# A change to a kernel

A Trainium2 kernel in Tile. Each change is traced through the code before it is run; then its result is given, and at the end why.

## The inputs

From the reference program:

~~~python
D_MODEL = 2048
BATCH = 1
SEQ = 512
DEPTH = 1
DEC_BATCH = 8
DEC_SEQ = 4
PAST_LEN = 2048
PAGE_SIZE = 128
A_HEADS = 8
A_KV_HEADS = 4
A_HEAD_DIM = 128
A_WIDTH = A_HEADS * A_HEAD_DIM
A_KV_WIDTH = A_KV_HEADS * A_HEAD_DIM
IDX_HEADS = 16
IDX_DIM = 64
TOPK_MAX = 256
Q_BLOCK = 128
ROPE_THETA = 10000.0
CHUNK = 128
B_GROUPS = 8
B_GROUP_DIM = 128
B_WIDTH = B_GROUPS * B_GROUP_DIM
N_MEM = 256
M_HEADS = 4
M_HEAD_DIM = 256
M_WIDTH = M_HEADS * M_HEAD_DIM
EPS = 1e-6
SPLIT_SIZES = (A_WIDTH, A_KV_WIDTH, A_KV_WIDTH, IDX_HEADS * IDX_DIM, IDX_DIM, IDX_HEADS, A_WIDTH,
               B_WIDTH, B_WIDTH, B_WIDTH,
               M_WIDTH, M_WIDTH,
               D_MODEL, D_MODEL, D_MODEL)
D_IN = sum(SPLIT_SIZES)
kernel_name = "hybrid_dsa_chunkmlp_memxattn_step"
_gather_rows = jax.vmap(lambda rows, idx: rows[idx])
_first_inputs = setup_inputs
_narrow_inputs = setup_inputs
~~~

The reference program's inputs, by name, type and shape:

~~~text
x_prompt: float32 [1, 512, 2048]
x_sample: float32 [8, 4, 2048]
cache_k: float32 [160, 128, 4, 128]
cache_v: float32 [160, 128, 4, 128]
cache_kidx: float32 [160, 128, 64]
cache_mem_k: float32 [8, 256, 4, 256]
cache_mem_v: float32 [8, 256, 4, 256]
page_table: int32 [8, 16]
mem_prompt: float32 [1, 256, 2048]
g_pre: float32 [2048]
w_in: float32 [2048, 15440]
g_q: float32 [128]
g_k: float32 [128]
g_mq: float32 [256]
g_mk: float32 [256]
g_mem: float32 [2048]
w_mem_kv: float32 [2048, 2048]
g_sgu: float32 [1024]
w_s: float32 [8, 128, 128]
b_s: float32 [8, 128]
w_pa: float32 [1024, 2048]
w_pb: float32 [1024, 2048]
w_pc: float32 [1024, 2048]
w_out: float32 [2048, 2048]
~~~

## The kernel

This version passes the check below. Parts that the changes do not touch are left out, as marked.

~~~python
from collections import deque
from contextlib import ExitStack
import concourse.bass as bass
import concourse.tile as tile
from concourse import mybir
from concourse._compat import with_exitstack
F32 = mybir.dt.float32
F32R = mybir.dt.float32r
BF16 = mybir.dt.bfloat16
I32 = mybir.dt.int32
U32 = mybir.dt.uint32
AF = mybir.ActivationFunctionType
OP = mybir.AluOpType
AX = mybir.AxisListType
PSUM = bass.MemoryType.PSUM
DRAM = bass.MemoryType.DRAM
D = 2048
KT = 16
TP = 512
NS = 32
T = TP + NS
TH = T // 2
EPS = 1e-6
MASKED = -2.0e38
TAKEN = -3.0e38
SA = 128.0 ** -0.5
SC = 256.0 ** -0.5
PW = 512
NRAW = 6
NW = 4
# ... lines 31 to 36 stand in the diff
C_AG, C_BU, C_BV, C_BG, C_CQ, C_CG, C_RA, C_RB, C_RC = (
    3152, 4176, 5200, 6224, 7248, 8272, 9296, 11344, 13392)
class Engine:
    def __init__(self, flow, engine, key):
        self.flow, self.engine, self.key = flow, engine, key
    def __getattr__(self, op):
        f = getattr(self.engine, op)
        def call(*args, **kwargs):
            r = f(*args, **kwargs)
            self.flow.enter(self.key, op, args, kwargs)
            return r
        return call
class Flow:
# ... lines 50 to 56 stand in the diff
        seen = self.tags.setdefault(tn.tag, [])
        n = bufs or tn.bufs or tn.tag_meta.bufs
        if len(seen) >= n:
            self.ready[tn.name] = self.used.get(seen[-n], 0.0)
        seen.append(tn.name)
        return ap
    def sooner(self, a, b, margin):
        now = self.t["pe"]
        return max(self.t[a], now) + margin <= max(self.t[b], now)
    def due(self, *aps):
        return max(self.ready.get(a.tensor.name, 0.0) for a in aps) + SLACK
    def enter(self, key, op, args, kwargs):
        aps = []
        for x in list(args) + list(kwargs.values()):
            if isinstance(x, bass.AP):
                aps.append(x)
            elif isinstance(x, bass.IndirectOffsetOnAxis):
                aps.append(x.ap)
        out = kwargs.get("out", args[0] if args else None)
        outs = [a for a in (out, kwargs.get("accum_out")) if isinstance(a, bass.AP)]
        ins = [a for a in aps if not any(a is o for o in outs)]
# ... lines 78 to 88 stand in the diff
        for a in ins:
            m = 1
            for d in a.shape[1:]:
                m *= d
            if key != "pe":
                n = max(n, m)
        if key == "pe":
            if op == "transpose":
                c = 0.109
            elif ins[0].dtype == F32R:
                c = n / 2400 + 0.003 if n >= 192 or ins[0].shape[-1] <= 32 else 0.213
            else:
                c = max(n / 600, 0.213) / (4 if kwargs.get("tile_position") else 1)
        elif "dma" in op:
            size = 4 * n * out.shape[0]
            self.t[key] = start + (1.1 if key == "pool" else 0.1)
            start += 1.7 if key == "pool" else 1.0
            self.t["dma"] = max(start, self.t["dma"]) + size / 360e3
            end = self.t["dma"] + 1.0
            for a in aps:
                self.used[a.tensor.name] = max(self.used.get(a.tensor.name, 0.0), end)
            for a in outs:
                self.ready[a.tensor.name] = end
                self.by[a.tensor.name] = "dma"
            return
        elif key == "act":
            c = n / 1200 + (0.19 if "accum_out" in kwargs else 0.09)
            func = args[2] if op == "activation" else None
            if func in (AF.Exp, AF.Sigmoid) and func != self.table:
# ... lines 118 to 124 stand in the diff
        end = start + c
        self.log(key, op, start, end)
        self.t[key] = end
        for a in aps:
            self.used[a.tensor.name] = max(self.used.get(a.tensor.name, 0.0), end)
# ... lines 130 to 135 stand in the diff
        w = s[1]
        return w is None or (w() if callable(w) else w <= self.t["pe"] + 0.05)
    def _step(self, s):
        try:
            s[1] = next(s[0])
            return True
        except StopIteration:
            return False
    def run(self, main, side):
        side = [[g, None] for g in side]
        main = [main, None]
        while main or side:
            moved = False
            for s in list(side):
                n = 0
                while n < 6 and self._awake(s):
# ... lines 152 to 168 left out
def decoder_step(
    ctx: ExitStack, tc: tile.TileContext,
    x_prompt, x_sample, cache_k, cache_v, cache_kidx, cache_mem_k, cache_mem_v, page_table,
    mem_prompt, g_pre, w_in, g_q, g_k, g_mq, g_mk, g_mem, w_mem_kv, g_sgu, w_s, b_s,
# ... lines 173 to 175 left out
):
    nc = tc.nc
    flow = Flow()
    V, S, G, PE, SP = (Engine(flow, e, k) for e, k in (
        (nc.vector, "dve"), (nc.scalar, "act"), (nc.gpsimd, "pool"), (nc.tensor, "pe"), (nc.sync, "sp")))
    due = flow.due
    xp = x_prompt.rearrange("b s d -> (b s) d")
    xs = x_sample.rearrange("b t d -> (b t) d")
    mem = mem_prompt.rearrange("b s d -> (b s) d")
    yp = y_prompt.rearrange("b s d -> (b s) d")
    ys = y_sample.rearrange("b t d -> (b t) d")
    consts = ctx.enter_context(tc.tile_pool(name="consts", bufs=1))
# ... lines 188 to 190 left out
    zp = ctx.enter_context(tc.tile_pool(name="zp", bufs=2, space=PSUM))
    sp = ctx.enter_context(tc.tile_pool(name="sp", bufs=1, space=PSUM))
    dram = ctx.enter_context(tc.tile_pool(name="dram", bufs=1, space=DRAM))
# ... lines 194 to 208 left out
    oa_d = scratch("oa_d", [1024, T])
    oc_d = scratch("oc_d", [1024, T])
    ga_d = scratch("ga_d", [1024, T])
    gb_d = scratch("gb_d", [1024, T])
    gc_d = scratch("gc_d", [1024, T])
# ... lines 214 to 217 left out
    def sm(shape, name, dt=F32, bufs=None):
        return flow.tile(small, shape, dt, name, bufs=bufs)
    def psum_tile(tag):
        return flow.tile(sp, [128, 512], F32, tag, bufs=2 if tag == "pa" else 1)
    def psum(tag):
        t = psum_tile(tag)
        yield due(t)
        return t
    def bcast(dst, src_ap, n, parts=128):
        SP.dma_start(dst, bass.AP(tensor=src_ap.tensor, offset=src_ap.offset, ap=[[0, parts], [1, n]]))
    ident = consts.tile([128, 128], F32, name="ident")
    warm = consts.tile([128, 1], F32, name="warm")
    G.memset(warm, 0.0)
    S.activation(warm, warm, AF.Identity, scale=1.0)
    G.memset(ident, 0.0)
    G.affine_select(out=ident, in_=ident, pattern=[[-1, 128]], compare_op=OP.not_equal,
                    fill=1.0, base=0, channel_multiplier=1)
    junks = deque(consts.tile([128, 256], BF16, name="junk_v%d" % i) for i in range(4))
# ... lines 236 to 245 stand in the diff
        v, i, y, t = (sm([128, 8], name + x, dt, bufs=2)[:p, :w]
                      for x, dt in (("v", F32), ("i", I32), ("y", F32), ("t", F32)))
        V.tensor_scalar(v, ss, 1.0 / n, EPS, op0=OP.mult, op1=OP.add)
        V.tensor_scalar(i, v.bitcast(I32), 1, None, op0=OP.logical_shift_right)
        V.tensor_scalar(i, i, -1.0, 1597463007.0, op0=OP.mult, op1=OP.add)
        cur = i.bitcast(F32)
        for _ in range(3):
            V.tensor_mul(t, cur, cur)
# ... lines 254 to 257 left out
    def split_from(hi, lo, src):
        S.copy(hi, src)
        V.tensor_sub(lo, src, hi)
    def mm3(out, a, b, start=True, stop=True):
        PE.matmul(out, a[0], b[0], start=start, stop=False)
        PE.matmul(out, a[0], b[1], start=False, stop=False)
        PE.matmul(out, a[1], b[0], start=False, stop=stop)
    def tr(out, in_):
        p = in_.shape[0]
        PE.transpose(out, in_, ident[:p, :p])
# ... lines 268 to 270 left out
    class Weights:
# ... lines 272 to 284 left out
        def stream(self):
            i = 0
            while i < len(self.parts):
                while self.loaded < min(i + NRAW, len(self.parts)):
# ... lines 289 to 293 left out
                pool = ep if i < len(mem_units) * 16 and i % 2 else wp
                hi, lo = (flow.tile(pool, [128, PW], F32R, x, bufs=4)[:, :n] for x in ("whi", "wlo"))
                S.copy(hi, raw)
                (G if flow.sooner("pool", "dve", PM) else V).tensor_sub(lo, raw, hi)
# ... lines 298 to 318 left out
    def columns(w, c0, m, kts, rhs, done, cond=None):
# ... lines 320 to 322 left out
        def emit(z, h, hl):
            for kk in range(n):
                kt = h * n + kk
                xh, xl = rhs(kt)
                for wt, xt in ((0, 0), (0, 1), (1, 0)):
                    for a in range(2):
                        PE.matmul(z[:m, a, :TH], hl[wt][:, kk, :], (xh, xl)[xt][:, a * TH:(a + 1) * TH],
                                  start=(kt == 0 and wt + xt == 0), stop=(kt == kts - 1 and wt == 1))
                if kk % 2 == 1:
                    yield
# ... lines 333 to 338 stand in the diff
    gB = ep.tile([128, D], F32, name="gB")
    flags = {}
    def have(*names):
        return lambda: all(n in flags for n in names)
    def xin():
        return flow.tile(ep, [128, D], F32, "xin", bufs=2)
    def sumsq_rows(src, n, p):
        jk = flow.tile(ep, [128, D], BF16, "junk", bufs=1)
        ss = sm([128, 1], "ss")
        S.activation(jk[:p], src, AF.Square, accum_out=ss[:p])
        return ss[:p]
    def early_stream():
        rows = []
        for t in range(2):
            mt = xin()
            for q in range(2):
                cs = slice(q * 1024, (q + 1) * 1024)
                SP.dma_start(mt[:, cs], mem[t * 128:(t + 1) * 128, cs])
            rows.append(mt)
        for _ in range(NRAW):
# ... lines 359 to 362 left out
        yield due(grows)
        tr(gps[:, :18], grows)
        V.tensor_copy(gT, gps[:, :18])
        tags = ("pa", "pa", "pp", "ps")
        n = 0
        for q in range(4):
            for t in range(2):
                yield due(rows[t])
                tp = yield from psum(tags[n % 4])
                n += 1
                for kk in range(4):
                    kt = q * 4 + kk
                    tr(tp[:, kk * 128:(kk + 1) * 128], rows[t][:, kt * 128:(kt + 1) * 128])
                yield due(tp)
                for m in range(2):
                    for kk in range(4):
# ... lines 379 to 382 left out
                        if m == 0:
                            S.activation(hi, src, AF.Identity, scale=gcol)
                        else:
                            V.scalar_tensor_tensor(lo, src, gcol, hi, op0=OP.mult, op1=OP.subtract)
            flags["mem%d" % q] = 1
        for t in range(2):
            ss = sumsq_rows(rows[t], D, 128)
            flags["memrs%d" % t] = rsqrt(ss, D, 128, 1, "mrs%d" % t)
        flags["mem"] = 1
# ... lines 392 to 409 left out
        for t in range(5):
# ... lines 411 to 413 left out
            for q in range(4):
                yield due(xt)
                tp = yield from psum(tags[n % 4])
                n += 1
                for kk in range(4):
                    kt = q * 4 + kk
                    tr(tp[:, kk * 128:kk * 128 + p], xt[:p, kt * 128:(kt + 1) * 128])
                yield due(tp)
                src = tp.rearrange("p (k t) -> p k t", k=4)[:, :, :p]
                split_from(hT[0][:, q * 4:q * 4 + 4, t * 128:t * 128 + p],
                           hT[1][:, q * 4:q * 4 + 4, t * 128:t * 128 + p], src)
            fetch(t + 2)
        flags["h"] = 1
    def h_rhs(kt):
        return hT[0][:, kt, :], hT[1][:, kt, :]
    def mem_unit(c):
# ... lines 430 to 432 left out
        def emit(z, h, hl):
            for kk in range(n):
                kt = h * n + kk
                while "mem%d" % (kt // 4) not in flags:
                    yield have("mem%d" % (kt // 4))
# ... lines 438 to 441 left out
        def done(z):
            mos = []
            for t in range(2):
                mo = flow.tile(ep, [128, 512], F32, "mo", bufs=3)
                S.activation(mo, z[:, t, :], AF.Identity, scale=flags["memrs%d" % t])
                mos.append(mo)
            for t in range(2):
                mo = mos[t]
                if c < 2:
                    ss = sm([128, 2], "ss2")
# ... lines 452 to 465 left out
        return Unit(parts, emit, done, after=have("mem"))
# ... lines 467 to 471 left out
    def keep_z(job, m=128):
        def done(z):
            zc = flow.tile(mpool["z"], [128, T], F32, "zc", bufs=NZ)
            S.copy(halves(zc[:m]), z[:m])
            live[0] += 1
            jobs.append(job(zc))
        return done
    def r_done(n, f):
        def done(z):
            sg = flow.tile(mpool["r"], [128, T], F32, "rz", bufs=1)
            S.activation(halves(sg), z, AF.Sigmoid)
            SP.dma_start(r_d[n][f * 128:(f + 1) * 128, :], sg)
        return done
    def in_unit(c0, job, m=128):
        return columns(w_in, c0, m, KT, h_rhs, keep_z(job, m), zfree)
    r_units = deque(columns(w_in, c0 + f * 128, 128, KT, h_rhs, r_done(n, f))
                    for n, c0 in (("b", C_RB), ("c", C_RC), ("a", C_RA)) for f in range(KT))
    mem_units = [mem_unit(c) for c in range(4)]
    in_units = []
    JOB = {}
    def late(name, *a):
        return lambda zc: JOB[name](zc, *a)
    def with_r(unit, n=1):
        in_units.append(unit)
        for _ in range(n):
            if r_units:
                in_units.append(r_units.popleft())
    first = in_unit(C_AQI, late("qi", 0))
    first.cond = lambda: zfree() and "h" in flags
    in_units.append(first)
    for m in range(1, 8):
        in_units.append(in_unit(C_AQI + m * 128, late("qi", m)))
    in_units.append(in_unit(C_AKI, late("ki"), 80))
    for g in range(4):
        in_units.append(in_unit(C_AK + g * 128, late("k", g)))
        with_r(in_unit(C_AV + g * 128, late("v", g)))
        in_units.append(in_unit(C_AQ + 2 * g * 128, late("q", 2 * g)))
        with_r(in_unit(C_AQ + (2 * g + 1) * 128, late("q", 2 * g + 1)))
    for g in range(8):
        with_r(in_unit(C_BV + g * 128, late("bv", g)), g % 2)
# ... lines 512 to 526 stand in the diff
    o_parts = {}
    mT = []
    mstate = {}
    def o_rhs(n):
        return lambda k: o_parts[n, k]
    def merge_done(n, f):
        def done(z):
            mstate["evac"](n, f, z)
        return done
    merge_units = []
    for n, w in (("b", w_pb), ("c", w_pc), ("a", w_pa)):
        for f in range(KT):
            u = columns(w, f * 128, 128, 8, o_rhs(n), merge_done(n, f))
            u.cond = (lambda n: lambda: (n, 7) in o_parts)(n)
            merge_units.append(u)
    out_units = [columns(w_out, f * 128, 128, KT, lambda k: (mT[0][:, k, :], mT[1][:, k, :]),
                         (lambda f: lambda z: mstate["out"](f, z))(f)) for f in range(KT)]
    weights.add(mem_units + in_units + tail_units + merge_units + out_units)
    wstream = weights.stream()
    class Until:
        def __init__(self, gen):
            self.gen, self.wait, self.over = gen, None, False
        def phase(self, limit):
            while not self.over and not limit():
# ... lines 551 to 566 left out
    flow.run(phase_main(mem_units, "mem"), [early_stream(), ws.phase(lambda: "mem" in ended)])
    early.close()
    side = ExitStack()
    def pool(name):
        return side.enter_context(tc.tile_pool(name=name, bufs=1))
# ... lines 572 to 575 left out
        return flow.tile(tpool, [128, T], dt, name, tag="tp", bufs=4)
    def KK(name="kk", dt=F32R, n=512):
        return flow.tile(kpool, [128, T], dt, name, tag="kk", bufs=8)[:, :n]
    def PT(name="pt", dt=F32):
        return flow.tile(apool, [128, 512], dt, name, tag="pt", bufs=4)
    def PH(name="ph", dt=F32R):
        return flow.tile(apool, [128, 512], dt, name, tag="ph", bufs=4)
# ... lines 583 to 590 left out
    def v4(ap, a=4):
        return ap[:, :512].rearrange("p (a b) -> p a b", a=a)
# ... lines 593 to 610 left out
    def rope_rows(src, blk, cos, sin, p):
        sw = TP_("sw")
        for b in range(p // blk):
            o, i = b * blk, (b ^ 1) * blk
            S.copy(sw[o:o + blk], src[i:i + blk])
        V.tensor_mul(src[:p], src[:p], cos[:p])
        G.tensor_mul(sw[:p], sw[:p], sin[:p])
        yield due(sw)
        V.tensor_add(src[:p], src[:p], sw[:p])
    def sample_tr(src, n=128):
        tp = yield from psum("pp")
        tr(tp[:NS, :n], src[:n, TP:])
        yield due(tp)
        o = sm([NS, 128], "orow2", bufs=3)
        S.copy(o[:, :n], tp[:NS, :n])
        yield due(o)
        return o[:, :n]
    def prompt_tr(src, n=128):
        tp = yield from psum("pp")
        for t in range(4):
            tr(tp[:, t * n:(t + 1) * n], src[:n, t * 128:(t + 1) * 128])
        yield due(tp)
        return tp[:, :4 * n].rearrange("p (t c) -> p t c", t=4)
    def job_qi(zc, m):
# ... lines 635 to 639 left out
        if m == 7:
            flags["qi"] = 1
    def job_ki(zc):
        yield due(zc)
        wi = TP_("wi")
        S.activation(wi[:16], zc[64:80], AF.Identity, scale=0.03125)
        yield from rope_rows(zc, 32, tab["cosi"], tab["sini"], 64)
        V.tensor_copy(zc[64:128], zc[:64])
        split_from(kih, kil, zc)
        tp = yield from psum("pp")
        for t in range(4):
            tr(tp[:, t * 16:(t + 1) * 16], wi[:16, t * 128:(t + 1) * 128])
        tr(tp[:NS, 64:80], wi[:16, TP:])
# ... lines 653 to 657 left out
        flags["ki"] = 1
        tp = yield from prompt_tr(zc, 64)
        o = TP_("orow")
        ov = o[:, :256].rearrange("p (t c) -> p t c", t=4)
        S.copy(ov, tp)
# ... lines 663 to 667 left out
    def rope_table(g):
# ... lines 669 to 672 left out
        gb = sm([128, 128], "gb128", bufs=1)
        bcast(gb, g, 128)
        yield due(cs, gb)
        for k, (i, o) in enumerate(((0, 0), (1, 64), (0, 64), (1, 0))):
            V.tensor_mul(t[:, k], cs[:, i], gb[:, None, o:o + 64].to_broadcast([128, 4, 64]))
        return t
    def norm_rope(zc, tb):
        tp = yield from prompt_tr(zc)
        y = v4(TP_("y"))
        S.copy(y, tp)
        ss = sm([128, 4], "ss4", bufs=2)
        for t in range(4):
            S.activation(junk_a, y[:, t, :], AF.Square, accum_out=ss[:, t:t + 1])
# ... lines 686 to 689 left out
        o, u = v4(TP_("yo")), v4(TP_("yu"))
        V.tensor_mul(o[:, :, :64], y[:, :, :64], tb[:, 0])
        V.tensor_mul(u[:, :, :64], y[:, :, 64:], tb[:, 1])
        G.tensor_mul(u[:, :, 64:], y[:, :, :64], tb[:, 3])
# ... lines 694 to 712 left out
    def job_v(zc, g):
# ... lines 714 to 717 left out
        tp = yield from prompt_tr(zc)
        live[0] -= 1
        o = v4(TP_("vrow"))
        S.copy(o, tp)
# ... lines 722 to 724 left out
    def job_q(zc, h):
# ... lines 726 to 731 left out
        if h % 2:
            flags["kvq%d" % (h // 2)] = 1
    def job_cq(zc, h, dt):
# ... lines 735 to 737 left out
        tp = yield from prompt_tr(zc)
        for t in range(4):
            S.activation(junk_a, tp[:, t, :], AF.Square, accum_out=ssc[dt][:, t:t + 1])
        SP.dma_start(cq_d[(2 * h + dt) * 128:(2 * h + dt + 1) * 128, :], zc[:, :TP])
        live[0] -= 1
        if dt:
            ss = sm([128, 4], "ssc", bufs=1)
# ... lines 745 to 747 left out
            flags["cq%d" % h] = 1
    ssc = [K1([128, 4], "ssc%d" % i) for i in range(2)]
    def job_bv(zc, g):
        yield due(zc)
        gc = slice(g * 128, (g + 1) * 128)
        o2 = yield from sample_tr(zc)
        SP.dma_start(bv_d[TP:, gc], o2)
        S.activation(junk_a[:NS], o2, AF.Square, accum_out=ssq[:NS, 4, g:g + 1])
        tp = yield from prompt_tr(zc)
        live[0] -= 1
        o = v4(TP_("bvrow"))
        S.copy(o, tp)
        for t in range(4):
            S.activation(junk_a, o[:, t, :], AF.Square, accum_out=ssq[:, t, g:g + 1])
        yield due(o)
        SP.dma_start(bvd[:, :, gc], o)
        if g == 7:
            flags["bv"] = 1
    mix = {}
    def job_bu(zc, g):
        yield due(zc)
        yield have("mix%d" % g)
# ... lines 770 to 773 left out
    def silu_times(zc, o, dst):
        sg = TP_("sg")
        S.activation(sg, zc, AF.Sigmoid)
        V.tensor_mul(o, o, zc)
        yield due(sg)
        V.tensor_mul(o, o, sg)
        live[0] -= 1
        yield due(o)
        SP.dma_start(dst, o)
    def job_bg(zc, g):
# ... lines 784 to 791 stand in the diff
        yield due(zc, o)
        yield from silu_times(zc, o, g_d[rows, :])
    JOB.update(qi=job_qi, ki=job_ki, k=job_k, v=job_v, q=job_q, cq=job_cq, bv=job_bv, bu=job_bu, bg=job_bg,
               gate=job_gate)
    def post_stream():
        t = RP("itab")
        for i, n in enumerate(("cosi", "sini")):
            tab[n] = t[:, i * T:(i + 1) * T]
            SP.dma_start(tab[n], rope_tab_i[i])
        while True:
# ... lines 802 to 804 left out
            yield from jobs.popleft()
    rope_tab_i = rope_tab.rearrange("a t c -> a (t c)")[:2].rearrange("a (p t) -> a p t", p=128)
    def page_rows():
        ptb = sm([128, 8], "ptb", I32, 1)
        for b in range(8):
            SP.dma_start(ptb[:, b:b + 1], bass.AP(tensor=page_table.tensor, offset=page_table.offset + 16 * b,
                                                  ap=[[1, 16], [0, 8], [1, 1]]))
        yield due(ptb)
        pio = sm([128, 1], "pio", I32, 1)
        G.iota(pio, pattern=[[0, 1]], base=0, channel_multiplier=1)
        V.tensor_scalar(pio, pio, 7, None, op0=OP.bitwise_and)
        piof = sm([128, 1], "piof", bufs=1)
        V.tensor_scalar(piof, pio, 4.0, None, op0=OP.mult)
        ptf = sm([128, 8], "ptf", bufs=1)
        V.tensor_scalar(ptf, ptb, 32.0, piof, op0=OP.mult, op1=OP.add)
        idx = sm([128, 4, 8], "kgi", U32, 1)
# ... lines 821 to 824 left out
    def sample_index():
# ... lines 826 to 829 left out
        def fetch(n):
            if n < len(order):
                c, pr = order[n]
                kg = TS("kg")
                for e in range(2):
                    G.indirect_dma_start(out=kg[:, e * 256:(e + 1) * 256], out_offset=None, in_=kidx_rows,
# ... lines 836 to 838 left out
        wz = sm([128, 4, NS], "wz", bufs=1)
        G.memset(wz, 1.0)
        G.affine_select(out=wz, in_=wz, pattern=[[128, 4], [-16, NS]], compare_op=OP.is_ge, fill=0.0,
                        base=0, channel_multiplier=1)
        G.affine_select(out=wz, in_=wz, pattern=[[-128, 4], [16, NS]], compare_op=OP.is_ge, fill=0.0,
                        base=15, channel_multiplier=-1)
        nb = sm([NS, NS], "nb", bufs=1)
        G.memset(nb, 0.0)
        G.affine_select(out=nb, in_=nb, pattern=[[-4, 8], [-1, 4]], compare_op=OP.is_ge, fill=MASKED,
                        base=0, channel_multiplier=1)
        G.affine_select(out=nb, in_=nb, pattern=[[4, 8], [0, 4]], compare_op=OP.is_ge, fill=MASKED,
                        base=3, channel_multiplier=-1)
        for n in range(4):
            fetch(n)
        yield have("qi", "ki")
        qs0 = PT("qs0").rearrange("p (j t) -> p j t", j=16)
        for e in range(2):
            SP.dma_start(qs0[e * 64:(e + 1) * 64], qsv[:, :, TP:])
        wcol = sm([128, 4], "wcol", bufs=1)
# ... lines 858 to 860 left out
        for hf in range(2):
            ph = slice(hf * 64, hf * 64 + 64)
            for bq in range(2):
                qz = v4(PT("qz"))
# ... lines 865 to 868 left out
                pair = v4(KK()), v4(KK())
                split_from(pair[0], pair[1], qz)
# ... lines 871 to 873 left out
        V.tensor_mul(wz, wz, wcol[:, :, None].to_broadcast([128, 4, NS]))
        split_from(wzh, wzl, wz)
        scv = sc[:, :2048].rearrange("q (p c s r) -> q c r s p", c=4, s=2, r=2)
        def weigh(acc, dots, n, pr):
            rh, rl = PH("rh")[:, :n], PH("rl")[:, :n]
            S.activation(rh, dots, AF.Relu)
# ... lines 880 to 882 left out
        for n, (c, pr) in enumerate(order):
            if pr == 0:
                acc = yield from psum("ps")
            kg = got.pop(n)
            yield due(kg)
            tp = yield from psum("pa")
            for s in range(4):
                tr(tp[:, s * 128:(s + 1) * 128], kg[:, s * 128:(s + 1) * 128])
            yield due(tp)
            fetch(n + 4)
            kh, kl = PH("kh"), PH("kl")
            split_from(kh, kl, tp)
            yield due(kl)
            dots = yield from psum("pa")
# ... lines 897 to 903 left out
            if pr == 3:
                yield due(acc)
                for r in range(2):
                    S.copy(scv[:, c, r], acc[:NS, r * 256:(r + 1) * 256].rearrange("q (s p) -> q s p", s=2))
        acc = yield from psum("ps")
        for pr in range(4):
            dots = yield from psum("pa")
# ... lines 911 to 917 left out
        flags["sidx"] = 1
    def prompt_index():
        G.memset(selb[0], 0.0)
        G.affine_select(out=selb[0], in_=selb[0], pattern=[[-1, 128]], compare_op=OP.is_ge, fill=-1e30,
                        base=0, channel_multiplier=1)
# ... lines 923 to 932 left out
        for n, (blk, j0) in enumerate(order):
# ... lines 934 to 960 left out
            if j0 == 12:
                G.affine_select(out=acc[:, blk * 128:], in_=acc[:, blk * 128:], pattern=[[-1, 128]],
                                compare_op=OP.is_ge, fill=MASKED, base=0, channel_multiplier=1)
# ... lines 964 to 981 left out
    def softmax_rows(p_ap, mx, scale):
# ... lines 983 to 988 left out
        S.activation(p_ap, p_ap, AF.Exp, bias=nm, scale=scale, accum_out=s_)
        ri = sm([128, 1], "ri")
        V.reciprocal(ri, s_)
        V.tensor_scalar(p_ap, p_ap, ri, None, op0=OP.mult)
    def attend(g):
        yield have("kvq%d" % g, "sel1", "sel2", "sel3")
        raws = []
        for d, c in ((k_d, g), (q_d, 2 * g), (q_d, 2 * g + 1), (v_d, g)):
            raw = v4(PT("araw"))
            SP.dma_start(raw, rows4(d)[:, :, c * 128:(c + 1) * 128])
            raws.append(raw)
        parts = []
        for raw in raws:
            yield due(raw)
            if raw is not raws[3]:
                tp = yield from psum("pa")
                for t in range(4):
                    tr(tp[:, t * 128:(t + 1) * 128], raw[:, t, :])
                yield due(tp)
                raw = v4(tp)
            hl = KK(), KK()
            split_from(v4(hl[0]), v4(hl[1]), raw)
            parts.append(hl)
        kk, qq, vv = parts[0], parts[1:3], parts[3]
        yield due(vv[1])
        for blk in range(4):
# ... lines 1015 to 1017 left out
            for r in range(2):
                s = yield from psum("pa")
                mm3(s[:, :nk], [x[:, cols] for x in qq[r]], [x[:, :nk] for x in kk])
                ss.append(s)
            pts = []
            for r in range(2):
                yield due(ss[r])
                pt = PT()
                mx = sm([128, 1], "mx")
                V.tensor_tensor_reduce(pt[:, :nk], ss[r][:, :nk], selb[blk], 1.0, TAKEN, OP.add, OP.max, mx)
                softmax_rows(pt[:, :nk], mx, SA)
                pts.append(pt)
            yield due(*pts)
            pT = {}
            for k0 in range(0, blk + 1, 2):
                n = min(2, blk + 1 - k0)
                tp = yield from psum("pa")
                for kb in range(n):
                    for r in range(2):
                        tr(tp[:, kb * 256 + r * 128:kb * 256 + (r + 1) * 128],
                           pts[r][:, (k0 + kb) * 128:(k0 + kb + 1) * 128])
                yield due(tp)
                ph, pl = PH(), PH()
                split_from(ph[:, :n * 256], pl[:, :n * 256], tp[:, :n * 256])
# ... lines 1042 to 1044 left out
            o = yield from psum("pa")
# ... lines 1046 to 1050 left out
            S.copy(ot, o[:, :256])
            yield due(ot)
            SP.dma_start(oa_d.rearrange("(h d) t -> d h t", d=128)[:, 2 * g:2 * g + 2, cols],
                         ot.rearrange("p (r q) -> p r q", r=2))
        flags["att%d" % g] = 1
    def mem_attend(h):
        raws = []
        for d in (mk_d, mv_d):
            raw = PT("mraw")
            SP.dma_start(raw.rearrange("p (t c) -> p t c", t=2),
                         d.rearrange("(t p) c -> p t c", p=128)[:, :, h * 256:(h + 1) * 256])
            raws.append(raw)
        yield have("cq%d" % h)
        cqr = PT("cqraw"), PT("cqraw")
# ... lines 1065 to 1067 left out
        for dt in range(2):
# ... lines 1069 to 1071 left out
            S.activation(hl[0], cqr[dt], AF.Identity, scale=gcol)
            V.scalar_tensor_tensor(hl[1], cqr[dt], gcol, hl[0], op0=OP.mult, op1=OP.subtract)
            cq.append(hl)
        yield due(*raws)
        tp = yield from psum("pa")
        for dt in range(2):
            for t in range(2):
                tr(tp[:, (dt * 2 + t) * 128:(dt * 2 + t + 1) * 128],
                   raws[0][:, t * 256 + dt * 128:t * 256 + (dt + 1) * 128])
        mv = KK(), KK()
        split_from(mv[0], mv[1], raws[1])
        yield due(tp)
        mk = KK(), KK()
        split_from(mk[0], mk[1], tp)
        yield due(mk[1], cq[1][1])
        for b2 in range(2):
            s = yield from psum("pa")
# ... lines 1089 to 1094 left out
            pt = PT()
            S.copy(pt, s)
            mx = sm([128, 2], "mx2", bufs=2)
# ... lines 1098 to 1102 left out
            tp = yield from psum("pa")
            for mt in range(2):
                for bb in range(2):
                    tr(tp[:, mt * 256 + bb * 128:mt * 256 + (bb + 1) * 128],
                       pt[:, bb * 256 + mt * 128:bb * 256 + (mt + 1) * 128])
            yield due(tp)
            ph, pl = PH(), PH()
            split_from(ph, pl, tp)
            yield due(pl)
            o = yield from psum("pa")
            for dt in range(2):
                for mt in range(2):
                    mm3(o[:, dt * 256:(dt + 1) * 256],
                        [x[:, mt * 256 + dt * 128:mt * 256 + (dt + 1) * 128] for x in mv],
                        [x[:, mt * 256:(mt + 1) * 256] for x in (ph, pl)], start=mt == 0, stop=mt == 1)
            yield due(o)
            ots = OT(), OT()
            for dt in range(2):
                S.copy(ots[dt], o[:, dt * 256:(dt + 1) * 256])
# ... lines 1122 to 1128 stand in the diff
        bcast(bs_b.rearrange("p g c -> p (g c)"), b_s, 1024)
        vrs = sm([128, 8], "vrs", bufs=1)
        yield have("bv")
        yield due(ssq)
        for p, t0, t1 in ((128, 0, 4), (NS, 4, 5)):
            ss = sm([128, 4], "ssb", bufs=1)
# ... lines 1135 to 1186 stand in the diff
                         bs_b[:, g, None, :].to_broadcast([128, 4, 128]))
            V.tensor_add(out[:, 512:].rearrange("p (n q) -> p n q", n=8),
                         s2[:, :NS].rearrange("p (n q) -> p n q", n=8),
                         bs_b[:, g, None, :4].to_broadcast([128, 8, 4]))
            mix[g] = out
            flags["mix%d" % g] = 1
# ... lines 1193 to 1203 stand in the diff
        for r in range(32):
            m8 = sm([NS, 8], "m8s", bufs=2)
            V.max(out=m8, in_=sc)
            yield idle(A1)
            V.max_index(out=sidx[:, r * 8:(r + 1) * 8], in_max=m8, in_values=sc)
            yield idle(A1)
            V.match_replace(out=sc, in_to_replace=m8, in_values=sc, imm_value=TAKEN)
            yield idle(A1)
        s6 = [t[:NS, i * 256:(i + 1) * 256] for t in (TS("loc"), TS("loc"), TS("loc")) for i in range(2)]
        pgf, off, row, eq, pgu = s6[0], s6[1], s6[2], s6[3], s6[4].bitcast(U32)
        V.tensor_scalar(pgu, sidx, 7, None, op0=OP.logical_shift_right)
        V.tensor_scalar(sidx, sidx, 127, None, op0=OP.bitwise_and)
        V.tensor_copy(pgf, pgu)
        V.tensor_copy(off, sidx)
        ptq = sm([NS, 16], "ptq", I32, 1)
        SP.dma_start(ptq, bass.AP(tensor=page_table.tensor, offset=page_table.offset, ap=[[16, 8], [0, 4], [1, 16]]))
        yield due(ptq)
        ptqf = sm([NS, 16], "ptqf", bufs=1)
# ... lines 1222 to 1227 left out
        V.scalar_tensor_tensor(row, row, 128.0, off, op0=OP.mult, op1=OP.add)
        V.tensor_scalar(eq, pgf, 16.0, -1e30, op0=OP.is_equal, op1=OP.mult)
        for dst, rw in ((gidx, row), (smask, eq)):
            yield due(rw)
            tp = yield from psum("ps")
            for h in range(2):
                tr(tp[:, h * NS:(h + 1) * NS], rw[:, h * 128:(h + 1) * 128])
            yield due(tp)
            V.tensor_copy(dst, tp[:, :2 * NS].rearrange("p (h i) -> p h i", h=2))
        add = sm([NS, 4], "add4", bufs=1)
        V.tensor_scalar(add, sc[:, 2048:2052], -2.5e38, -1e30, op0=OP.is_gt, op1=OP.mult)
        nm = sm([NS, NS], "nm32", bufs=1)
        V.tensor_copy(nm.rearrange("p (b t) -> p b t", b=8), add[:, None, :].to_broadcast([NS, 8, 4]))
        G.affine_select(out=nm, in_=nm, pattern=[[-4, 8], [0, 4]], compare_op=OP.is_ge, fill=-1e30,
                        base=0, channel_multiplier=1)
        G.affine_select(out=nm, in_=nm, pattern=[[4, 8], [0, 4]], compare_op=OP.is_ge, fill=-1e30,
                        base=3, channel_multiplier=-1)
        yield due(nm)
        SP.dma_start(nm_d, nm)
        for gq in range(2):
            src = nm_d[gq * 16:(gq + 1) * 16, :]
            SP.dma_start(nmask[:, gq, :], bass.AP(tensor=src.tensor, offset=src.offset, ap=[[NS, 16], [0, 8], [1, NS]]))
    class Gathers:
# ... lines 1251 to 1253 left out
        def fetch(self, n):
            while self.next < min(n + self.ahead, 2 * NS):
                k = self.next
                self.tiles[k] = t = TS(self.name)
                G.indirect_dma_start(out=t, out_offset=None, in_=self.cache,
                                     in_offset=bass.IndirectOffsetOnAxis(ap=gidx[:, k % 2, k // 2:k // 2 + 1], axis=0))
                self.next += 1
    def sample_norm(src_d, heads, hd, g, dsts, rope, then=None):
# ... lines 1262 to 1264 left out
        for c in range(0, heads, per):
# ... lines 1266 to 1269 left out
            ss = sm([NS, 4], "sns", bufs=1)[:, :per]
# ... lines 1271 to 1277 left out
            if rope:
# ... lines 1279 to 1281 left out
                ct, st = (rope[:, i, None, :].to_broadcast([NS, 4, 64]) for i in range(2))
# ... lines 1283 to 1289 left out
            if then:
                tp = yield from psum("ps")
                for h in range(per):
                    tr(tp[:, h * NS:(h + 1) * NS], o[:, h * hd:(h + 1) * hd])
# ... lines 1294 to 1297 left out
    def sample_softmax(src, groups, scale, dst, new=None, new_dst=None):
        for gq in range(groups):
            yield due(src)
            tp = yield from psum("ps")
            for h in range(2):
                tr(tp[:, h * 128:(h + 1) * 128], src[:, h, gq * 128:(gq + 1) * 128])
# ... lines 1304 to 1308 left out
            mx = sm([128, 1], "mx")
# ... lines 1310 to 1312 left out
            tp = yield from psum("ps")
            if new is not None:
                tr(tp[:NS, 256:384], pt[:, 256:])
            for h in range(2):
                tr(tp[:, h * 128:(h + 1) * 128], pt[:, h * 128:(h + 1) * 128])
# ... lines 1318 to 1323 left out
    def out_features(o, pick):
        oc = TS("oc")
        S.copy(oc, o)
        yield due(oc)
        tp = yield from psum("ps")
        for k in range(4):
            tr(tp[:, k * 128:(k + 1) * 128], oc[:, k * 128:(k + 1) * 128])
# ... lines 1331 to 1334 left out
    def sample_work():
# ... lines 1336 to 1346 left out
        tp = yield from psum("ps")
# ... lines 1348 to 1394 left out
        vn = TS("vnew")[:NS]
# ... lines 1396 to 1539 left out
        for n, g_d in (("b", gb_d), ("c", gc_d), ("a", ga_d)):
# ... lines 1541 to 1595 left out
def kernel(**inputs):
# ... lines 1597 to 1603 left out
    for name in _INS + ['rope_tab']:
        a = _rope_tables() if name == 'rope_tab' else _np.ascontiguousarray(inputs[name])
        arrays[f"in_{name}_dram"] = a
        args.append(nc.dram_tensor(f"in_{name}_dram", a.shape, _mybir.dt.from_np(a.dtype), kind="ExternalInput").ap())
    for i, (shape, dtype) in enumerate(_OUTS):
        dt = _mybir.dt.from_np(_np.dtype(dtype))
        args.append(nc.dram_tensor(f"out_{i}_dram", shape, dt, kind="ExternalOutput").ap())
# ... lines 1611 to 1614 left out
~~~

## The check

Each version is built for the chip and then run in the instruction-level simulator with its race detector on. The run must end, and the outputs must be finite and agree with the reference within bounds. A version can fail by a data race, a semaphore race, a deadlock, NaN or inf, wrong values, a read of memory that it has not written, or a refusal by the build. The simulator fills memory that was never written with NaN and refuses most reads of bytes that still belong to an earlier tile. Tile gives a tile its slot at its first write; tiles of one tag take their slots in the order in which the code first writes them, while other ready work may be reordered; a deadlock over slots is found when the kernel is built.

## Change 1, to the kernel above

~~~diff
--- before.py
+++ after.py
@@ -31,6 +31,7 @@
 NZ = 3
 NG = 5
 SLACK = 0.1
+R1, R2 = 8, 0
 PM = 0.5
 A1, A2, A3 = 4.0, 1.0, 4.0
 C_AQ, C_AK, C_AV, C_AQI, C_AKI = 0, 1024, 1536, 2048, 3072
@@ -50,7 +51,7 @@
     def __init__(self):
         self.t = dict.fromkeys(("pe", "act", "dve", "pool", "sp", "dma"), 0.0)
         self.ready, self.used, self.by, self.tags = {}, {}, {}, {}
-        self.table = None
+        self.table, self.last = None, {}
     def tile(self, pool, shape, dt, name, tag=None, bufs=None):
         ap = pool.tile(shape, dt, name=name, tag=tag or name, bufs=bufs)
         tn = ap.tensor
@@ -78,11 +79,17 @@
         start = self.t[key]
         for a in ins:
             n = a.tensor.name
-            start = max(start, self.ready.get(n, 0.0) + (0.13 if key == "dve" or self.by.get(n) != key else 0.0))
+            start = max(start, self.ready.get(n, 0.0) + (0.13 if self.by.get(n) != key else 0.0))
         for a in outs:
             n = a.tensor.name
             if self.by.get(n) != key:
                 start = max(start, self.ready.get(n, 0.0))
+        if key == "dve":
+            spots = [(a.tensor.name, a.offset) for a in outs]
+            for x in spots + [(a.tensor.name, a.offset) for a in ins]:
+                start = max(start, self.last.get((x, 0), 0.0) + 0.13)
+            for x in spots:
+                start = max(start, self.last.get((x, 1), 0.0) + 0.13)
         n = 1
         for d in out.shape[1:]:
             n *= d
@@ -118,7 +125,7 @@
                 self.table = func
                 c += 1.28
         elif key == "dve":
-            fast = op in ("tensor_copy", "tensor_scalar") and ins and ins[0].space != PSUM
+            fast = op in ("tensor_copy", "tensor_scalar") and len(ins) == 1 and ins[0].space != PSUM
             c = n * (0.00052 if fast else 0.00104) * (6 if op == "reciprocal" else 1) + 0.065
         else:
             c = n * 0.0024 + 0.1
@@ -130,6 +137,11 @@
         for a in outs:
             self.ready[a.tensor.name] = end
             self.by[a.tensor.name] = key
+        if key == "dve":
+            for a in outs:
+                self.last[(a.tensor.name, a.offset), 0] = end
+            for a in ins:
+                self.last[(a.tensor.name, a.offset), 1] = end
     def log(self, *what):
         pass
     def _awake(self, s):
@@ -236,10 +248,7 @@
     def junk(p, n):
         junks.rotate()
         return junks[0][:p, :n]
-    junk_a = consts.tile([128, 128], F32, name="junk_a")
-    grows = consts.tile([18, 128], F32, name="grows")
-    SP.dma_start(grows[0:16], g_mem.rearrange("(k p) -> k p", p=128))
-    SP.dma_start(grows[16:18], g_mq.rearrange("(k p) -> k p", p=128))
+    junk_a = consts.tile([128, 128], BF16, name="junk_a")
     gT = consts.tile([128, 18], F32, name="gT")
     GMQ = 16
     def rsqrt(ss, n, p, w, name="rsq"):
@@ -333,6 +342,9 @@
         return Unit(parts, emit, lambda z: done(z[:, :, :TH]), cond)
     early = ExitStack()
     ep = early.enter_context(tc.tile_pool(name="early", bufs=1))
+    grows = ep.tile([18, 128], F32, name="grows")
+    SP.dma_start(grows[0:16], g_mem.rearrange("(k p) -> k p", p=128))
+    SP.dma_start(grows[16:18], g_mq.rearrange("(k p) -> k p", p=128))
     memT = [ep.tile([128, KT, 256], F32R, name="memT%d" % i) for i in range(2)]
     hT = [flow.tile(big, [128, KT, T], F32R, "x35") for i in range(2)]
     gmk_b = ep.tile([128, 256], F32, name="gmk_b")
@@ -512,15 +524,17 @@
     for h in range(4):
         for dt in range(2):
             with_r(in_unit(C_CQ + (2 * h + dt) * 128, late("cq", h, dt)), dt)
-    while len(r_units) > 3:
+    for _ in range(R1):
         in_units.append(r_units.popleft())
     for g in range(8):
         in_units.append(in_unit(C_BU + g * 128, late("bu", g)))
-        in_units.append(in_unit(C_BG + g * 128, late("bg", g)))
+        with_r(in_unit(C_BG + g * 128, late("bg", g)), R2)
+    while len(r_units) > 3:
+        in_units.append(r_units.popleft())
     for f in range(8):
-        in_units.append(in_unit(C_CG + f * 128, late("gate", f, oc_d, gc_d, "oc")))
+        in_units.append(in_unit(C_CG + f * 128, late("gate", f, oc_d, gc_d, "oc", "matt3")))
     for f in range(8):
-        in_units.append(in_unit(C_AG + f * 128, late("gate", f, oa_d, ga_d, "oa")))
+        in_units.append(in_unit(C_AG + f * 128, late("gate", f, oa_d, ga_d, "oa", "att3")))
     tail_units = []
     while r_units:
         (in_units if len(r_units) > 3 else tail_units).append(r_units.popleft())
@@ -784,8 +798,8 @@
         yield due(zc)
         yield from silu_times(zc, mix[g], gb_d[g * 128:(g + 1) * 128, :])
         flags["bg%d" % g] = 1
-    def job_gate(zc, f, o_d, g_d, ready):
-        yield have(ready)
+    def job_gate(zc, f, o_d, g_d, *ready):
+        yield have(*ready)
         o = TP_("ol")
         rows = slice(f * 128, (f + 1) * 128)
         SP.dma_start(o, o_d[rows, :])
@@ -1122,7 +1136,7 @@
             yield due(*ots)
             for dt in range(2):
                 SP.dma_start(oc_d[(2 * h + dt) * 128:(2 * h + dt + 1) * 128, b2 * 256:(b2 + 1) * 256], ots[dt])
-        flags["mem%d" % h] = 1
+        flags["matt%d" % h] = 1
     def mixing():
         gs_b, bs_b = (RP(n)[:, :1024].rearrange("p (g c) -> p g c", g=8) for n in ("gs_b", "bs_b"))
         bcast(gs_b.rearrange("p g c -> p (g c)"), g_sgu, 1024)
@@ -1135,52 +1149,59 @@
             V.tensor_reduce(ss[:p, :t1 - t0], ssq[:p, t0:t1, :], axis=AX.X, op=OP.add)
             V.tensor_copy(vrs[:p, t0:t1], rsqrt(ss[:p, :t1 - t0], 1024, p, t1 - t0))
         cvs = chunk_v_sample.rearrange("b t g d -> (b t) (g d)")
+        spread = sm([4, 8, 4], "spread", bufs=1)
+        V.tensor_copy(spread, ident[:4, None, :4].to_broadcast([4, 8, 4]))
+        own = sm([NS, 8, 4], "own", bufs=1)
+        G.memset(own, 1.0)
+        G.affine_select(out=own, in_=own, pattern=[[-4, 8], [0, 4]], compare_op=OP.is_ge, fill=0.0,
+                        base=0, channel_multiplier=1)
+        G.affine_select(out=own, in_=own, pattern=[[4, 8], [0, 4]], compare_op=OP.is_ge, fill=0.0,
+                        base=3, channel_multiplier=-1)
         got = {}
         def fetch(g):
             if g < 8:
                 gc = slice(g * 128, (g + 1) * 128)
-                vr, v2, wt = v4(PT("vr")), sm([NS, 128], "v2", bufs=2), PT("wt")
+                vr, v2, wt = v4(PT("vr")), sm([NS, 128], "v2", bufs=2), PT("wt")[:, :128]
                 SP.dma_start(vr, bvd[:, :, gc])
                 SP.dma_start(v2, bv_d[TP:, gc])
-                SP.dma_start(wt[:, :128], w_s[g])
+                SP.dma_start(wt, w_s[g])
                 got[g] = vr, v2, wt
         fetch(0)
         for g in range(8):
             gc = slice(g * 128, (g + 1) * 128)
             vr, v2, wt = got.pop(g)
             yield due(vr, v2, wt, gs_b, bs_b)
+            G.affine_select(out=wt, in_=wt, pattern=[[-1, 128]], compare_op=OP.is_ge, fill=0.0,
+                            base=0, channel_multiplier=1)
             fetch(g + 1)
-            tp = yield from psum("pa")
-            tr(tp[:, :128], wt[:, :128])
             for t in range(4):
                 V.scalar_tensor_tensor(vr[:, t, :], vr[:, t, :], vrs[:, t:t + 1], gs_b[:, g, :],
                                        op0=OP.mult, op1=OP.mult)
             V.scalar_tensor_tensor(v2, v2, vrs[:NS, 4:5], gs_b[:NS, g, :], op0=OP.mult, op1=OP.mult)
-            yield due(tp)
-            S.copy(wt[:, :128], tp[:, :128])
-            G.affine_select(out=wt[:, :128], in_=wt[:, :128], pattern=[[1, 128]], compare_op=OP.is_ge, fill=0.0,
-                            base=0, channel_multiplier=-1)
-            G.memset(wt[:NS, 128:160], 0.0)
-            SP.dma_start(cvs[:, gc], v2)
-            yield due(wt)
-            for b in range(8):
-                SP.dma_start(wt[b * 4:b * 4 + 4, 128 + b * 4:128 + b * 4 + 4], wt[:4, :4])
             vn = v4(PH("vnh")), v4(PH("vnl"))
             split_from(vn[0], vn[1], vr)
             vns = [sm([NS, 128], "vns%d" % i, F32R, 2) for i in range(2)]
             split_from(vns[0], vns[1], v2)
+            SP.dma_start(cvs[:, gc], v2)
             yield due(wt)
-            wh = PH("wh")
-            split_from(wh[:, :128], wh[:, 128:256], wt[:, :128])
-            split_from(wh[:NS, 256:288], wh[:NS, 288:320], wt[:NS, 128:160])
-            yield due(wh)
+            tp = yield from psum("pa")
+            tr(tp[:, :128], wt)
+            yield due(tp)
+            wh, w4 = PH("wh"), sm([4, 4], "w4", bufs=2)
+            S.copy(w4, tp[:4, :4])
+            split_from(wh[:, :128], wh[:, 128:256], tp[:, :128])
+            yield due(w4)
+            s2 = yield from psum("pa")
+            PE.matmul(s2[:NS, 64:68], spread.rearrange("p b q -> p (b q)"), w4, start=True, stop=True)
+            yield due(s2)
+            ws4 = sm([NS, 8, 4], "ws4", bufs=2)
+            V.tensor_mul(ws4, s2[:NS, None, 64:68].to_broadcast([NS, 8, 4]), own)
+            split_from(wh[:NS, 256:288], wh[:NS, 288:320], ws4.rearrange("p b q -> p (b q)"))
+            yield due(wh, vn[1])
             s = yield from psum("pa")
             for t in range(4):
                 mm3(s[:, t * 128:(t + 1) * 128], [x[:, t, :] for x in vn], (wh[:, :128], wh[:, 128:256]))
-            s2 = yield from psum("pa")
             mm3(s2[:, :NS], vns, (wh[:NS, 256:288], wh[:NS, 288:320]))
-            if g >= 4:
-                yield have("bg%d" % (g - 4))
             yield due(s2)
             out = KK("mix", F32, T)
             V.tensor_add(out[:, :512].rearrange("p (n q) -> p n q", n=4), s.rearrange("p (n q) -> p n q", n=4),
@@ -1193,11 +1214,13 @@
     def att_stream():
         yield from sample_index()
         yield from prompt_index()
+        yield have("kvq3")
+        yield from mixing()
+        yield have("bg7")
         for g in range(4):
             yield from attend(g)
         for h in range(4):
             yield from mem_attend(h)
-        yield from mixing()
     def sample_choice():
         yield have("sidx")
         yield due(sc)
~~~

### Trace

**Step 1. Hunks in order.**
- Constants: `R1, R2 = 8, 0` are added.
- `Flow`: `self.last` is added. The DVE start-time estimate now looks at (tensor name, offset), and the `fast` test asks `len(ins) == 1`.
- `junk_a` goes from F32 to BF16. `grows` moves from `consts` to `ep`.
- `in_units`: the r units are placed differently around the bu/bg pairs. Gate jobs take "matt3" or "att3" as an extra flag.
- `job_gate` takes `*ready`.
- `mem_attend` sets "matt%d" instead of "mem%d".
- `mixing`: the mask now precedes the transpose. The block-diagonal sample matrix comes from a matmul with `spread` and a multiply by `own`, not from eight DMAs. The wait on bg(g-4) is removed.
- `att_stream`: `mixing` moves ahead of `attend`, between waits on "kvq3" and "bg7".

**Step 2. Flow bookkeeping.** The store is `self.last[(a.tensor.name, a.offset), 0] = end`, whose key is the pair ((name, offset), 0). The lookup `self.last.get((x, 0), 0.0)` has x = (name, offset), so the keys agree. Every `a` in `outs` and `ins` is a `bass.AP`, and `bcast` already reads `.offset` from one. The numbers steer the Python emission order and, through `flow.sooner`, which engine takes a weight split; Tile makes the real dependencies from the accesses.

**Step 3. `junk_a` in BF16.** The printed users are `S.activation(junk_a, ..., AF.Square, accum_out=...)` in `norm_rope`, `job_cq` and `job_bv`. Does the sum lose precision? The Trainium skill's page on activation tables says the accumulator adds the fp32 results along the free dimension. The targets `ss`, `ssc` and `ssq` are separate from `junk_a`, so only the discarded output narrows.

**Step 4. `grows` in `ep`.** Its two DMAs write rows 0:16 and 16:18. `tr(gps[:, :18], grows)` reads all 18 rows in `early_stream`, before `early.close()`. Later code uses `gT`, which stays in `consts`.
Space per partition: `consts` loses 512 + 256 bytes and `ep` gains 512. `small` gains spread 128, own 128, w4 2×16 and ws4 2×128, which is 544. The late phase shrinks by 224 bytes and the early one grows by 288, before padding. The total cannot be formed from the printed lines.

**Step 5. Unit counts.** `r_units` starts at 48. The k/v/q loop pops 8, the bv loop 4 and the cq loop 4, leaving 32. `R1` pops 8, leaving 24; `with_r(..., 0)` pops none. `while len(r_units) > 3` pops 21, and 3 go to `tail_units`, as before. No unit is lost or doubled.

**Step 6. Flags, looking for a circular wait.** `att_stream` waits for "kvq3", then "bv" inside `mixing`, then "bg7". Jobs come off one queue in unit order: qi, ki, k/v/q, bv, cq, bu/bg, gates. Jobs up to cq wait on nothing in `mixing`, as far as printed. `job_bu` waits on "mix%d", set after each `out`; `mixing` itself does not wait on bu or bg.
With `NZ = 3`, bu0, bg0 and bu1 can fill the zc slots and stall the main stream until mix0 exists, but mixing needs no later unit. After bg7, `attend` sets att0..3 and `mem_attend` sets matt0..3; cq0..3 come before bu. The gates wait on those and on "oc"/"oa", which unseen lines set.
Could a reader miss the old "mem3"? `early_stream` already sets mem0..mem3, so such a wait would be met anyway.

**Step 7. Gate reads.** Gates read `oc_d` and `oa_d`. Formerly bg jobs waited on `mixing`, which ran after the attention, so the order was implied. Now `yield have(*ready)` with "matt3" or "att3" keeps the reads after the last `SP.dma_start(oc_d...)` and `SP.dma_start(oa_d...)` in program order. That closes it for the prompt columns.

**Step 8. "kk" slots without the bg(g-4) wait.** Tag "kk" has 8 slots. Mix 0 takes one, mix 3 the fourth, mix 7 the eighth. Earlier kk tiles belong to `sample_index`, whose reads are all emitted before it returns. A ninth comes only from `attend`, after `have("bg7")`, which is set after the last `SP.dma_start(dst, o)` from mix 7. In the printed code no slot has to wait for a reader emitted later. Whether another stream uses "kk" meanwhile is in lines left out.

**Step 9. "pt", "ph" and RP slots.** Each g takes two pt tiles (vr, wt). `fetch(0)` takes two, `fetch(1)` the other two. At g = 1, `fetch(2)` needs g = 0's slots, whose reads (`split_from(vn..., vr)`, `tr(..., wt)`) were emitted in trip 0. At g = 7 `fetch(8)` does nothing. For ph, the tiles vnh, vnl and wh are three of 4; vnl of g = 1 reuses vnh of g = 0, last read by the s matmuls of trip 0. `gs_b` and `bs_b` take RP slots; the wait on "kvq3" puts them after the last q job. The RP count is left out.

**Step 10. PSUM "pa", two banks.** Order: tp, s2, s. tp is read by `S.copy(w4, ...)` and the split; s2 takes the other bank; s needs tp's bank, whose readers are already emitted. In s2 the first matmul writes [:32, 64:68], and `V.tensor_mul(ws4, ...)` reads it. Then `mm3(s2[:, :NS], ...)` begins with start=True. On the PSUM page this clears bits over the bank, not data, and the 64:68 group is complete and consumed. Is that write ordered after the read? It needs wh[:32, 256:320], made from ws4, and Tile also serializes a same-bank pair of two engines within one tile, as here. The four s groups run one after another, each finished before the next start.

**Step 11. Values.** The mask keeps p − j ≥ 0 on wt[p, j]; transposed, T[j, q] keeps q ≥ j, matching the old condition. spread[j, b·4+q] = ident[j, q], so the product row b·4+j is w4[j, :] = T[j, :4]. `own` at partition p, block b keeps 4b ≤ p ≤ 4b+3: p = 0 gives b = 0, p = 13 gives b = 3, p = 31 gives b = 7. So ws4[b·4+j, b, q] = T[j, q], zero elsewhere: the old block diagonal. The new matmul takes fp32 operands, so no rounding split is lost.

**Step 12. Legality.** `affine_select` on Pool touches only SBUF tiles (wt, own). `V.tensor_mul(ws4, PSUM, SBUF)` has one PSUM input, within the PSUM page's limit for VectorE. The split of tp likewise reads one PSUM operand. spread and w4 both start at partition 0 with K = 4; the output is 32×4 in one bank. All of spread, own, w4 and ws4 is written before being read, and wh is read only on [:128, :256] and [:32, 256:320], both written.

**Step 13. Weighing.** No printed line yields a fault. The riskiest new access is the reuse of s2 for the small product and then the sample result, closed by the chain ws4 → wh → `mm3(s2[:, :NS], ...)`. Remaining doubt, in order: a slot deadlock through hidden users of "kk" or RP now that mixing runs earlier, then hidden waits in `sample_work`, then early-phase space. The forecast is a pass.

Verdict before the run: it passes the check (chance of passing: 72 in 100).

### Result

The version passed the check.

## Why change 1 passed

A near version produced NaN or inf:

~~~text
NonfiniteError: oc_d_90 has 32768 nan elements, 47.05882352941176%
~~~

From that version to this one:

~~~diff
--- before.py
+++ after.py
@@ -533,5 +533,5 @@
         in_units.append(r_units.popleft())
     for f in range(8):
-        in_units.append(in_unit(C_CG + f * 128, late("gate", f, oc_d, gc_d, "oc", "mem3")))
+        in_units.append(in_unit(C_CG + f * 128, late("gate", f, oc_d, gc_d, "oc", "matt3")))
     for f in range(8):
         in_units.append(in_unit(C_AG + f * 128, late("gate", f, oa_d, ga_d, "oa", "att3")))
@@ -1137,5 +1137,5 @@
             for dt in range(2):
                 SP.dma_start(oc_d[(2 * h + dt) * 128:(2 * h + dt + 1) * 128, b2 * 256:(b2 + 1) * 256], ots[dt])
-        flags["mem%d" % h] = 1
+        flags["matt%d" % h] = 1
     def mixing():
         gs_b, bs_b = (RP(n)[:, :1024].rearrange("p (g c) -> p g c", g=8) for n in ("gs_b", "bs_b"))
~~~

The change could most easily break at the gate jobs' read of `oc_d`. In the earlier kernel `mixing` ran after `mem_attend`. Since `job_bu` waits on "mix%d" and `post_stream` runs jobs one after another, the gates came after the attention's writes. Running `mixing` first removes that order, so it now rests on `yield have(*ready)` with "matt3", which `mem_attend` sets only after its last `SP.dma_start(oc_d[...` for h = 3.

The near version shows what that name prevents. There the gate waited on "oc" and "mem3", and `early_stream` had already run `flags["mem%d" % q] = 1` for q 0 to 3. So "mem3" held nothing back, and the gate waited only for "oc", which lines left out set. The message fits: 32768 NaN are 128 rows × 256 columns, and 256/544 is 47.06%. One 256-column half of a [128, 544] read was unwritten, likely `b2` = 1 of a block whose first half was already emitted; the message names no rows.

The rule comes from the code: a flag must be set only after the write it stands for has been emitted. Tile orders a read only after writes emitted before it, and the message reports the unwritten DRAM as NaN.

On a chip. No chip run of this version is shown, and a pass in the simulator leaves that open.

The trace in hindsight. The forecast was right. Step 7 decided it, with "matt3" and "att3" placed after the last writes; step 6 saw that "early_stream already sets mem0..mem3", the near version's fault.

Step 7 is false in "Formerly bg jobs waited on `mixing`": the printed `yield have("mix%d" % g)` stands in `job_bu`, and `job_bg` begins with `yield due(zc)`. The order held because the jobs run in sequence.

Step 13 ranked the `s2` reuse as riskiest; the near run failed at the gate's read instead. The other counts hold when recomputed. Steps 4, 6, 8 and 9 rested partly on left-out lines; the pass settles for the build and the simulator the doubts about space, slots and hidden waits.

To carry over. When a change reorders streams in a kernel whose DRAM scratch reads are ordered only by program-order flags, find every line that sets the awaited flag, and check that no earlier phase sets the same name.
